# A change to a kernel

A Trainium2 kernel in raw Bass. Each change is traced through the code before it is run; then its result is given, and at the end why.

## The inputs

From the reference program:

~~~python
D_MODEL = 1024
BATCH = 1
SEQ = 256
DEPTH = 2
N_HEADS_MLA = 8
MLA_QK_NOPE = 64
MLA_QK_ROPE = 32
MLA_V = 64
MLA_Q_RANK = 768
MLA_KV_RANK = 256
MLA_QK = MLA_QK_NOPE + MLA_QK_ROPE
N_HEADS_SB = 8
SB_HEAD = 64
N_HEADS_MOBA = 8
MOBA_HEAD = 64
MOBA_BLOCK = 256
MOBA_TOPK = 3
MOBA_Q_CHUNK = 32
Q_BLOCK = 128
ROPE_THETA = 500000.0
PARTIAL_ROPE_DIM = MOBA_HEAD // 4
D_FF = 4 * D_MODEL
N_BRANCH = 3
EPS = 1e-6
NEG_INF = -1e30
W_MLA = N_HEADS_MLA * MLA_V
W_SB = N_HEADS_SB * SB_HEAD
W_MOBA = N_HEADS_MOBA * MOBA_HEAD
IN_SPLITS = (MLA_Q_RANK, MLA_KV_RANK, MLA_QK_ROPE, 3 * W_SB, 3 * W_MOBA, N_BRANCH * D_MODEL)
D_IN = sum(IN_SPLITS)
SPLIT_POINTS = [int(v) for v in np.cumsum(IN_SPLITS)[:-1]]
HEAD_DIM = 64
FOX_HEADS = 4
NSA_HEADS = 8
NSA_KV_GROUPS = 2
DIL_HEADS = 4
MIX_WIDTH = (FOX_HEADS + NSA_HEADS + DIL_HEADS) * HEAD_DIM
DIL_PATTERNS = ((128, 1), (512, 4), (2048, 16))
ROPE_DIM = HEAD_DIM // 4
CMP_BLOCK = 32
CMP_STRIDE = 16
CMP_HIDDEN = 4 * HEAD_DIM
def setup_inputs(seed=0):
    out = dict(first_inputs(seed))
    for name, value in second_inputs(seed + 1).items():
        if name != "x":
            out[name + "_2"] = value
    return out
def setup_inputs(seed=0):
    import zlib
    import numpy as np
    out = dict(_drawn_inputs(seed))
    spreads = {}
    factors = {'norm1_g': 4.941,
     'norm2_g': 2.817,
     'q_norm_g': 8.0,
     'kv_norm_g': 8.0,
     'b_nsa_gate_2': 22.605,
     'cmp_pos_k_2': 8.0,
     'conv_b_2': 5.143}
    for name, (base, spread) in spreads.items():
        noise = np.random.default_rng([zlib.crc32(name.encode()), seed]).standard_normal(out[name].shape)
        drawn = base * np.exp(spread * noise) if base else spread * noise
        out[name] = __import__('jax').numpy.asarray(drawn.astype(out[name].dtype))
    for name, factor in factors.items():
        out[name] = (out[name] * factor).astype(out[name].dtype)
    return out
~~~

## The kernel

This version passes the check below. Parts that the changes do not touch are left out, as marked.

~~~python
import contextlib
import itertools
import math
import numpy as np
import concourse.bass as bass
from concourse import mybir
F32 = mybir.dt.float32
F32R = mybir.dt.float32r
I32 = mybir.dt.int32
ACT = mybir.ActivationFunctionType
ALU = mybir.AluOpType
AX = mybir.AxisListType
P = 128
S, D, DEPTH = 256, 1024, 2
T = S // P
# ... lines 16 to 83 left out
    after = np.where(i[None, :] > i[:, None], 0.0, NEG)
# ... lines 85 to 88 left out
        seen = ends[None, :] <= t * P + i[:, None]
# ... lines 90 to 95 left out
def two_blocks(nc, x_in, c_in, positions, w_ada, b_ada, norm1_g, norm2_g, w_in, q_norm_g, w_uq,
# ... lines 97 to 101 left out
    with ctx:
# ... lines 103 to 120 left out
        wide = sb("wide", [P, T, D])
# ... lines 122 to 124 left out
        rowbc = sb("rowbc", [P, 2, D])
# ... lines 126 to 135 left out
        stat = sb("stat", [P, 24])
# ... lines 137 to 165 left out
        wideT = wide[:, :, :].rearrange("p t n -> p (t n)").rearrange("p (c s) -> p c s", s=S)
# ... lines 167 to 196 left out
        for_dve = Tiles("for_dve", banks[2:6])
        outputs = Tiles("outputs", banks[6:8])
# ... lines 199 to 208 left out
        out_stored = sem("out_stored")
        act_chain, dve_chain, pool_chain = sem("act_chain"), sem("dve_chain"), sem("pool_chain")
        pos_cast = sem("pos_cast")
        angles = sem("angles")
        sines = sem("sines")
        c_exp = sem("c_exp")
        c_ready = sem("c_ready")
        ada_used = sem("ada_used")
        ada_ready = sem("ada_ready")
        zeroed = sem("zeroed")
        squares = sem("squares")
        rstd_ready = sem("rstd_ready")
        scaled = sem("scaled")
        part_ready = sem("part_ready")
        evac_act = sem("evac_act")
        ready_dve = sem("ready_dve")
        merged = sem("merged")
        s_masked = sem("s_masked")
        s_exp = sem("s_exp")
        weights_ready = sem("weights_ready")
        p_ready = sem("p_ready")
        sb_log, sb_raw, sb_keep = sem("sb_log"), sem("sb_raw"), sem("sb_keep")
        sb_total, sb_masked, sb_ready = sem("sb_total"), sem("sb_masked"), sem("sb_ready")
        evac_dve = sem("evac_dve")
        gates_ready = sem("gates_ready")
        conv_done = sem("conv_done")
        attention_out, gates_tile0 = [], []
        hid_split = sem("hid_split")
        in_2_tile0 = []
        deep_tile0 = []
        hid_tile0 = []
        stick_tile0, conv_tile0 = [], []
        fox_in, fox_log, fox_lf = sem("fox_in"), sem("fox_log"), sem("fox_lf")
        nsa_in, nsa_exp = sem("nsa_in"), sem("nsa_exp")
        win_ready = sem("win_ready")
        pc_in, pc_exp, pc_out = sem("pc_in"), sem("pc_exp"), sem("pc_out")
        high_ready = sem("high_ready")
        low_ready = sem("low_ready")
        feat_high = sem("feat_high")
        feat_first, feat_last = sem("feat_first"), sem("feat_last")
        conv_base, silu_in, silu_out = sem("conv_base"), sem("silu_in"), sem("silu_out")
        PARTS1, PARTS2 = 8, 8
        def rows_of(w, n0, n1, c0, c1):
            return w[n0 * P:n1 * P, c0:c1].rearrange("(k p) n -> p k n", p=P)
        stream, split_units, plain_units, split_pieces, high_ring = [], [], [], [], []
        def piece(k, n, parts, reader="pe", split=False):
            return dict(k=k, n=n, parts=parts, reader=reader, split=split)
        def cols_piece(w, k0, k1, *cols, reader="pe", split=False):
            parts, at = [], 0
            for c0, c1 in cols:
                parts.append((slice(0, P), slice(0, k1 - k0), slice(at, at + c1 - c0), rows_of(w, k0, k1, c0, c1)))
# ... lines 260 to 265 left out
        def put(it, spare=None, later=False):
            u = len(stream)
            stream.append(it)
# ... lines 269 to 274 left out
            if it["split"]:
                q = len(split_pieces)
                split_pieces.append(it)
                if spare is None:
                    h = len(high_ring)
                    high_ring.append(it)
# ... lines 281 to 285 left out
        def plain(*pieces):
            plain_units.append(pieces)
# ... lines 288 to 290 left out
        def ada_piece():
            it = next(ada_of_layer)
            ada_pieces.append(it)
            put(it)
        def split(w, *cols, rows=(0, KD), per=2, beside=0, spare=None, later=False):
            pieces = [cols_piece(w, k0, k0 + per, *cols, split=True) for k0 in range(rows[0], rows[1], per)]
            split_units.append(pieces)
# ... lines 298 to 311 left out
        for l in range(LAYERS1):
# ... lines 313 to 318 left out
            layer1_at.append(len(stream))
# ... lines 320 to 341 left out
            ff1_at.append(len(stream))
# ... lines 343 to 348 left out
        for l in range(LAYERS2):
            layer2_at.append(len(stream))
# ... lines 351 to 353 left out
            for u in range(2):
                cols = slice(512 * u, 512 * u + 512)
                w = w_out_2[l]
                lo = FOX * HD
                lower = w[lo:lo + 4 * HD, cols].rearrange("(j p) n -> p j n", p=HD)
                upper = w[lo + 4 * HD:lo + 8 * HD, cols].rearrange("(j p) n -> p j n", p=HD)
                all_k, all_n = slice(0, 2), slice(0, 512)
                plain(cols_piece(w, 0, 2, (cols.start, cols.stop)),
                      *[piece(2, 512, [(slice(0, HD), all_k, all_n, lower[:, j:j + 2, :]),
                                       (slice(HD, P), all_k, all_n, upper[:, j:j + 2, :])]) for j in (0, 2)],
                      cols_piece(w, 6, 8, (cols.start, cols.stop)))
# ... lines 365 to 408 left out
        for j in range(DIL // 2):
            second_jobs.append(job([head(qz[:, 8 + h, :], flat(10 + j), proj2[:, :, DV + h * HD:DV + (h + 1) * HD])
# ... lines 411 to 413 left out
        for j in range(NSA // 2):
            for br, (vb, kt) in enumerate(((VS, 8), (VW, 9))):
                second_jobs.append(job([head(qz[:, 2 * j + g, :], flat(kt), proj2[:, :, vb + g * HD:vb + (g + 1) * HD],
# ... lines 417 to 420 left out
        LAST_PART = PARTS1 * LAYERS1 + (4 if LAYERS1 else 0) + PARTS2 * LAYERS2
# ... lines 422 to 425 left out
            def more(self, s, k=1):
                key = s.name
                self.n[key] = self.n.get(key, 0) + k
                self.eng.wait_ge(s, self.n[key])
        @block.sync
        def _(sp):
            def row_load(tile, r0, vec, told):
                sp.dma_start(prow[r0:r0 + vec.shape[0] // P, tile, :], vec.rearrange("(r p) -> r p", p=P)).then_inc(told, 16)
# ... lines 434 to 439 left out
            def load(u):
                it = stream[u]
                if u >= RAW:
                    last = stream[u - RAW]
                    sp.wait_ge(used_by[last["reader"]], last["turn"])
                for ps, ks, ns, src in it["parts"]:
                    sp.dma_start(it["raw"][ps, ks, ns], src).then_inc(w_loaded[it["slot"]], 16)
            def broadcast_rows(*rows):
                for a, row in enumerate(rows):
                    sp.dma_start(rowbc[:, a, :], row.partition_broadcast(P)).then_inc(bc_loaded, 16)
            row_load(0, 72, c_in[0], c_loaded)
            norm_rows(0, c_loaded)
            sp.dma_start(cst[:, 0:C_CAUS], table[:, 0:C_CAUS]).then_inc(const_loaded, 16)
            behind = 12
            for u in range(len(stream)):
                load(u)
                if u == 19:
                    norm_rows(1, rows_loaded)
                if u == 27:
                    sp.dma_start(cst[:, C_CAUS:], table[:, C_CAUS:]).then_inc(masks_loaded, 16)
                if u - behind in layer1_at:
                    l = layer1_at.index(u - behind)
                    if l:
                        sp.wait_ge(part_ready, PARTS1 * l)
                    broadcast_rows(b_ada[l, 2 * D:3 * D], b_ada[l, 5 * D:6 * D])
                if u - behind in ff1_at[-1:]:
                    sp.wait_ge(part_ready, PARTS1 * (LAYERS1 - 1) + 4)
                    broadcast_rows(final_norm_g)
                if u - behind in layer2_at:
                    l = layer2_at.index(u - behind)
# ... lines 470 to 479 stand in the diff
        @block.gpsimd
        def _(pool):
            seen = Seen(pool)
            chain = [0]
            def link(ins):
                chain[0] += 1
                ins.then_inc(pool_chain, 1)
                pool.wait_ge(pool_chain, chain[0])
            link(pool.memset(half[:, :], -0.5))
            def rstd(s0, width):
                seen.more(squares, T)
                link(pool.tensor_scalar(stat[:, s0:s0 + T], stat[:, s0:s0 + T], 1.0 / width, EPS, ALU.mult, ALU.add))
                pool.tensor_tensor(stat[:, s0 + T:s0 + 2 * T], stat[:, s0:s0 + T], half[:, 0:T], ALU.pow).then_inc(rstd_ready, 1)
            def rstd_parts(order):
                told = [0, 0]
                for t, hf in order:
                    seen.more(squares)
                    if hf == 0:
                        chain[0] += 1
                        told[t] = chain[0]
                        pool.tensor_scalar(stat[:, 4 + t:5 + t], stat[:, 2 * t:2 * t + 1], EPS, None, ALU.add).then_inc(pool_chain, 1)
                    else:
                        pool.wait_ge(pool_chain, told[t])
                        link(pool.tensor_tensor(stat[:, 6 + t:7 + t], stat[:, 2 * t + 1:2 * t + 2], stat[:, 4 + t:5 + t], ALU.add))
                        pool.tensor_tensor(stat[:, 8 + t:9 + t], stat[:, 6 + t:7 + t], half[:, 0:1], ALU.pow).then_inc(rstd_ready, 1)
            def softmax_heads(jobs):
                for i in range(2 * len(jobs)):
                    seen.more(weights_ready)
                    n = i % NSM
                    for t, a, z in ((0, 0, P), (1, P, 3 * P)):
                        ins = pool.tensor_tensor(sm[:, n, a:z], sm[:, n, a:z], rs[:, n, t:t + 1].to_broadcast([P, z - a]), ALU.mult)
# ... lines 511 to 530 left out
            for l in range(LAYERS2):
                pool.wait_ge(part_ready, x1 + PARTS2 * l)
# ... lines 533 to 538 left out
        def _(pe):
# ... lines 540 to 542 left out
            cut = iter(split_units)
            whole_units = iter(plain_units)
# ... lines 545 to 569 left out
            def flip_tile(ready, t):
                seen.more(ready)
                for j, r in enumerate((for_act, for_dve)):
                    b, _n = claim(r)
                    for c in range(4):
                        f = 4 * j + c
                        flip(b[:, c * P:(c + 1) * P], wide[:, t, f * P:(f + 1) * P], r.full if c == 3 else None)
# ... lines 577 to 588 left out
            def next_quarters():
                unit = next(cut)
                waited = set()
                def get(j):
                    if j not in waited:
                        waited.add(j)
# ... lines 595 to 601 left out
            def feature_parts(c, cols):
                return featT_r[:, c, cols], featL[:, c, cols]
            def tokens_by_quarters(rings):
                get, n = next_quarters()
                open_ = [claim(r)[0] for r in rings]
                for j in range(QUARTERS):
                    w = get(j)
                    for t in range(T):
                        for kk in range(2):
                            c = 2 * j + kk
                            features(c, [t])
                            three(open_[t][:, 0:n], feature_parts(c, slice(t * P, t * P + P)), (w[0][:, kk, :], w[1][:, kk, :]),
                                  c == 0, c == KD - 1, rings[t].full if c == KD - 1 else None)
                    owed.append((piece_used, 1))
            def tokens_by_tiles(r):
                get, n = next_quarters()
                for t in range(T):
                    b, _n = claim(r)
                    for j in range(QUARTERS):
                        w = get(j)
                        for kk in range(2):
                            c = 2 * j + kk
                            features(c, [t])
                            three(b[:, 0:n], feature_parts(c, slice(t * P, t * P + P)), (w[0][:, kk, :], w[1][:, kk, :]),
                                  c == 0, c == KD - 1, r.full if c == KD - 1 else None)
                        if t:
                            owed.append((piece_used, 1))
            def tokens_as_ready(second=None):
                get, n = next_quarters()
                for t, r in enumerate((outputs, for_dve)):
                    b, _n = claim(r)
                    for j in range(QUARTERS):
                        w = get(j)
                        for kk in range(2):
                            c = 2 * j + kk
                            features(c, [t])
                            three(b[:, 0:n], feature_parts(c, slice(t * P, t * P + P)), (w[0][:, kk, :], w[1][:, kk, :]),
# ... lines 639 to 641 left out
                        if t:
                            owed.append((piece_used, 1))
            def gate_quarters():
                for _ in range(4):
                    get, n = next_quarters()
                    for t in range(T):
                        b, _n = claim(outputs)
                        for j in range(QUARTERS):
                            w = get(j)
                            for kk in range(2):
                                c = 2 * j + kk
                                three(b[:, 0:n], feature_parts(c, slice(t * P, t * P + P)), (w[0][:, kk, :], w[1][:, kk, :]),
                                      c == 0, c == KD - 1, outputs.full if c == KD - 1 else None)
                            if t:
                                owed.append((piece_used, 1))
                            yield
            def some_quarters(quarters, n):
                for _ in range(n):
                    next(quarters)
            def channels(r, by_quarters):
                get, n = next_quarters()
                both = slice(0, S)
# ... lines 664 to 669 left out
                for j, tiles in steps:
                    w = get(j)
                    for i in tiles:
                        if open_[i] is None:
                            open_[i] = claim(r)[0]
                        for f in range(2):
                            cols = slice((2 * i + f) * P, (2 * i + f + 1) * P)
                            for kk in range(2):
                                c = 2 * j + kk
                                features(c, range(T))
                                a, b = (w[0][:, kk, cols], w[1][:, kk, cols]), feature_parts(c, both)
                                three(open_[i][:, f * S:(f + 1) * S], a, b, c == 0 and f == 0, c == KD - 1,
                                      r.full if f and c == KD - 1 else None)
                    if 1 in tiles:
                        owed.append((piece_used, 1))
            def linear(rings, src):
                pieces = next(whole_units)
                k, n = sum(it["k"] for it in pieces), pieces[0]["n"]
                for t, r in enumerate(rings):
                    b, _n = claim(r)
                    c = 0
                    for it in pieces:
# ... lines 692 to 696 left out
                        if t == len(rings) - 1:
                            owed.append((piece_used, 1))
            def linear_pair(src, ready, flip_after):
                units = [next(whole_units) for _ in range(2)]
                k = sum(it["k"] for it in units[0])
                for t, r in enumerate((for_dve, outputs)):
                    for u, pieces in enumerate(units):
                        b, _n = claim(r)
                        c = 0
                        for i, it in enumerate(pieces):
# ... lines 707 to 713 left out
                            if t:
                                owed.append((piece_used, 1))
            def linear_deep(chunks):
                owner = [for_dve, for_dve, outputs, outputs]
                deep_tile0.append((made[id(for_dve)], made[id(outputs)]))
                open_ = [claim(r)[0] for r in owner]
                for c0 in range(0, chunks, 4):
# ... lines 721 to 726 left out
                    for i, kk in steps:
                        t, cols = i // 2, slice(i % 2 * 512, i % 2 * 512 + 512)
# ... lines 729 to 731 left out
                        three(open_[i][:, :], h, (w[0][:, 0, cols], w[1][:, 0, cols]), c0 + kk == 0, last,
                              owner[i].full if last else None)
                        if i == 3:
                            owed.append((piece_used, 1))
# ... lines 736 to 783 left out
            def stick_heads(before_sums, behind_sums):
                zb = {}
                stick_tile0.append(made[id(for_dve)])
# ... lines 787 to 837 left out
            def modulation_here(pieces, between=None):
                b, _n = claim(outputs)
                for j, it in enumerate(pieces):
# ... lines 841 to 848 left out
                    owed.append((piece_used, 1))
            seen.more(zeroed)
            for l in range(LAYERS1):
# ... lines 852 to 888 left out
                gates_tile0.append(made[id(outputs)])
# ... lines 890 to 900 left out
                hid_tile0.append(made[id(for_act)])
# ... lines 902 to 906 left out
            for l in range(LAYERS2):
                flip_tile(scaled, 0)
                tokens_as_ready(scaled)
                in_2_tile0.append(made[id(for_act)])
# ... lines 911 to 928 left out
                pieces = next(whole_units)
                for c in range(16):
# ... lines 931 to 935 left out
                    if c % 4 == 3:
                        owed.append((piece_used, 2))
# ... lines 938 to 977 left out
                attention_out.append(made[id(outputs)])
                pe.wait_ge(outputs.read, made[id(outputs)])
                deep_tile0.append((made[id(for_dve)], made[id(outputs)]))
                linear_pair(lambda c, t: oT[:, c, t * P:(t + 1) * P], scaled, (1, 1))
                flip_tile(scaled, 1)
                conv_tile0.append(made[id(for_dve)])
# ... lines 984 to 987 left out
        def _(act):
            seen = Seen(act)
            chain, got, sums_done = [0], [0], [0]
            def link(ins):
                chain[0] += 1
                ins.then_inc(act_chain, 1)
                act.wait_ge(act_chain, chain[0])
# ... lines 995 to 999 left out
            def read(ins):
                ins.then_inc(for_act.read, 1)
            def copy_out(dst, src):
                read(act.activation(dst, src, ACT.Copy))
            cut = iter(split_pieces)
            def highs(n):
                for _ in range(n):
                    it = next(cut)
# ... lines 1008 to 1012 left out
            def sums(src, s0, width):
                for t in range(T):
                    act.wait_ge(squares, sums_done[0])
                    act.activation(scratch[:, 0:width], src[:, t, :], ACT.Square, accum_out=stat[:, s0 + t:s0 + t + 1]).then_inc(squares, 1)
                    sums_done[0] += 1
            IN_TURN = [(0, 0), (0, 1), (1, 0), (1, 1)]
            BY_HALVES = [(0, 0), (1, 0), (0, 1), (1, 1)]
            def square(src, t, hf):
                n = sums_done[0]
                if n >= 2:
                    act.wait_ge(squares, n - 1)
                act.activation(scratch[:, n % 2 * 512:n % 2 * 512 + 512], src, ACT.Square, scale=ROOT,
                               accum_out=stat[:, 2 * t + hf:2 * t + hf + 1]).then_inc(squares, 1)
                sums_done[0] += 1
            def square_parts(*order, wait=True):
                for t, hf in order:
                    if wait:
                        seen.more(part_ready)
                    square(x[:, t, hf * 512:hf * 512 + 512], t, hf)
            def square_banks(tile0, *order):
                for t, hf in order:
                    r = (for_dve, outputs)[t]
                    n = tile0[t] + hf
                    act.wait_ge(r.full, n + 1)
                    square(r.banks[n % len(r.banks)][:, :], t, hf)
            def high_features(t):
                cols = slice(t * P, (t + 1) * P)
                act.wait_ge(for_act.read, got[0])
                act.activation(featT_r[:, 0:4, cols], featF[:, 0:4, cols], ACT.Copy).then_inc(feat_high, 1)
            def features_out(gain=None, shift=None, parts=False, tiles=range(T)):
                for t in tiles:
                    b = tile()
                    if gain is None:
                        copy_out(featF[:, 0:4, t * P:(t + 1) * P], b[:, :].rearrange("p (c s) -> p c s", c=4))
                        if parts:
                            high_features(t)
                        continue
                    for f in range(4):
                        kw = dict(scale=gain[:, f:f + 1])
                        if shift is not None:
                            kw["bias"] = shift[:, f:f + 1]
                        dst = featF[:, f, :] if parts else lat(f)
                        ins = act.activation(dst[:, t * P:(t + 1) * P], b[:, f * P:(f + 1) * P],
                                             ACT.Identity if shift is not None else ACT.Copy, **kw)
                    read(ins)
                    if parts:
                        high_features(t)
            def turns_out(items):
                for j in range(0, len(items), 4):
# ... lines 1062 to 1066 left out
            def softmax_heads(jobs, beside=None):
                for i in range(len(jobs) + 2):
                    if beside is not None:
                        beside(i)
                    if i < len(jobs):
                        for e in range(2):
                            n = (2 * i + e) % NSM
                            seen.more(s_masked)
                            for t, cols in enumerate((slice(0, P), slice(P, 3 * P))):
                                ins = act.activation(sm[:, n, cols], sm[:, n, cols], ACT.Exp, scale=jobs[i]["scale"],
# ... lines 1077 to 1098 left out
            def columns_out(tiles, rows):
# ... lines 1100 to 1103 left out
                act.sem_inc(for_act.read, 1)
                act.sem_inc(c_exp, 1)
# ... lines 1106 to 1138 left out
            for l in range(LAYERS1):
# ... lines 1140 to 1162 left out
                act.sem_inc(evac_act, 1)
# ... lines 1164 to 1179 left out
                act.sem_inc(evac_act, 1)
# ... lines 1181 to 1217 left out
            for l in range(LAYERS2):
# ... lines 1219 to 1226 left out
                act.sem_inc(evac_act, 1)
# ... lines 1228 to 1308 left out
        def _(dve):
# ... lines 1310 to 1312 left out
            def link(ins):
                chain[0] += 1
                ins.then_inc(dve_chain, 1)
                dve.wait_ge(dve_chain, chain[0])
# ... lines 1317 to 1321 left out
            def read(r, ins):
                ins.then_inc(r.read, 1)
            def stored(r):
                dve.wait_ge(r.read, got[id(r)])
            def scale_tokens(tiles=range(T)):
                for t in tiles:
                    seen.more(rstd_ready)
                    dve.tensor_scalar(wide[:, t, :], x[:, t, :], stat[:, 8 + t:9 + t], None, ALU.mult).then_inc(scaled, 1)
            cut = iter(split_units)
# ... lines 1331 to 1333 left out
            def split_unit(between=None):
                for j, it in enumerate(next(cut)):
# ... lines 1336 to 1339 left out
            def first_quarters(n):
                if n and not begun:
                    begun.extend(next(cut))
# ... lines 1343 to 1351 left out
            def split_tokens(t):
                cols = slice(t * P, (t + 1) * P)
                link(dve.tensor_copy(featT_r[:, 4:8, cols], featF[:, 4:8, cols]))
                seen.more(feat_high)
                dve.tensor_tensor(featL[:, 0:4, cols], featF[:, 0:4, cols], featT_r[:, 0:4, cols].bitcast(F32),
                                  ALU.subtract).then_inc(feat_first, 1)
                dve.tensor_tensor(featL[:, 4:8, cols], featF[:, 4:8, cols], featT_r[:, 4:8, cols].bitcast(F32),
                                  ALU.subtract).then_inc(feat_last, 1)
            def features_out(gain=None, shift=None, parts=False, tiles=range(T)):
                for t in tiles:
                    cols = slice(t * P, (t + 1) * P)
                    b = tile(for_dve)
                    for f in range(4, 8):
                        src, dst = b[:, (f - 4) * P:(f - 3) * P], featF[:, f, cols] if parts else lat(f)[:, cols]
                        if gain is None:
                            src, dst = b[:, :].rearrange("p (c s) -> p c s", c=4), featF[:, 4:8, cols]
                            ins = dve.tensor_copy(dst, src)
                            break
                        if shift is None:
                            ins = dve.tensor_scalar(dst, src, gain[:, f:f + 1], None, ALU.mult)
                        else:
                            ins = dve.tensor_scalar(dst, src, gain[:, f:f + 1], shift[:, f:f + 1], ALU.mult, ALU.add)
                    read(for_dve, ins)
                    if parts:
                        stored(for_dve)
                        split_tokens(t)
            def turns_out(items):
                for j in range(2, len(items), 4):
                    b = tile(for_dve)
                    for i, it in enumerate(items[j:j + 2]):
                        for r0, r1, dst in it["dst"]:
                            ins = dve.tensor_scalar(dst[r0:r1, :], b[r0:r1, i * S:(i + 1) * S], it["scale"], None, ALU.mult)
                    read(for_dve, ins)
            ada_steps = iter(ada_pieces)
            ada_done = [0]
            def ada_step():
                it, n = next(ada_steps), ada_done[0]
# ... lines 1389 to 1391 left out
                for kk in range(2):
                    c = 2 * j + kk
                    row, by = it["raw"][:, kk, :], c_act[:, c:c + 1]
                    if c == 0:
                        link(dve.tensor_scalar(acc, row, by, None, ALU.mult))
                    else:
                        link(dve.scalar_tensor_tensor(out=acc, in0=row, scalar=by, in1=acc, op0=ALU.mult, op1=ALU.add))
                dve.sem_inc(ada_used, 1)
                if j == 3:
                    dve.sem_inc(ada_ready, 1)
            def some_steps(n):
                return lambda j: ada_step() if n == 4 or n == 2 and j % 2 else None
            def modulation_out(l, u, r=for_dve):
                b = tile(r)
                v, hf = u // 2, u % 2
                if v % 3 == 2:
                    dst = rowbc[:, v // 3, hf * 512:hf * 512 + 512]
                    read(r, dve.tensor_tensor(dst, b[:, :], dst, ALU.add))
                    return
                at = 16 * (v // 3) + 8 * (v % 3) + 4 * hf
                link(dve.tensor_tensor(mod[:, at:at + 4], b[:, 0:4], pcol[:, l, 24 + 4 * u:28 + 4 * u], ALU.add))
                dve.sem_inc(r.read, 1)
                if v % 3 == 1:
                    g = pcol[:, l, 8 * (v // 3) + 4 * hf:8 * (v // 3) + 4 * hf + 4]
                    link(dve.scalar_tensor_tensor(out=mod[:, at:at + 4], in0=mod[:, at:at + 4], scalar=1.0, in1=g,
                                                  op0=ALU.add, op1=ALU.mult))
                    if hf and r is for_dve:
                        dve.sem_inc(evac_dve, 1)
            def rope(x1, x2, table0, width, dims):
# ... lines 1421 to 1431 left out
                dve.tensor_tensor(scratch(0), x1, cos, ALU.mult)
                dve.tensor_tensor(scratch(1), x2, sin, ALU.mult)
                dve.tensor_tensor(scratch(2), x1, sin, ALU.mult)
                link(dve.tensor_tensor(scratch(3), x2, cos, ALU.mult))
                dve.tensor_tensor(x1, scratch(0), scratch(1), ALU.subtract)
                link(dve.tensor_tensor(x2, scratch(2), scratch(3), ALU.add))
            def gates_out():
                n = next(gate_cols)
# ... lines 1440 to 1443 left out
            def softmax_heads(jobs, beside=None, fill=None):
                both = ((0, 0, P), (1, P, 3 * P))
                for i in range(len(jobs) + 4):
                    if beside is not None:
                        beside(i)
                    if i < len(jobs):
                        j = jobs[i]
                        for e in range(2):
                            n = (2 * i + e) % NSM
                            b = tile(for_dve)
                            for t, a, z in both:
                                ins = dve.tensor_tensor_reduce(out=sm[:, n, a:z], in0=b[:, a:z],
                                                               in1=cst[:, j["mask"] + a:j["mask"] + z],
                                                               scale=1.0, scalar=-3e38, op0=ALU.add, op1=ALU.max,
                                                               accum_out=mx[:, n, t:t + 1])
                            link(ins)
                            dve.sem_inc(for_dve.read, 1)
                            dve.tensor_scalar(mx[:, n, :], mx[:, n, :], -j["scale"], None, ALU.mult).then_inc(s_masked, 1)
                    if 1 <= i < len(jobs) + 1:
                        j = jobs[i - 1]
                        for e in range(2):
                            n = (2 * (i - 1) + e) % NSM
                            seen.more(s_exp)
                            if j["weight"]:
                                for t, a, z in both:
                                    ins = dve.tensor_tensor_reduce(out=sm[:, n, a:z], in0=sm[:, n, a:z],
                                                                   in1=cst[:, C_DW + a:C_DW + z],
                                                                   scale=1.0, scalar=0.0, op0=ALU.mult, op1=ALU.add,
# ... lines 1472 to 1475 left out
                            if gate is not None:
                                g = gn[:, 1, :].rearrange("p (t n) -> p t n", t=T)[:, :, gate]
                                link(dve.tensor_tensor(rs[:, n, :], rs[:, n, :], g, ALU.mult))
                            dve.sem_inc(weights_ready, 1)
# ... lines 1480 to 1485 left out
            def stick_heads(beside, fill):
                z = {}
                for i in range(NH // 2 + 3):
# ... lines 1489 to 1491 left out
                    if i < NH // 2:
                        for h in (2 * i, 2 * i + 1):
                            z[h] = tile(for_dve)
                            seen.more(sb_log)
                            dve.scalar_tensor_tensor(out=sm[:, h % NSM, :], in0=z[h][:, 0:3 * P], scalar=0.0,
                                                     in1=pT[:, h % NPT, :], op0=ALU.max, op1=ALU.add).then_inc(sb_raw, 1)
                    if 1 <= i < NH // 2 + 1:
                        for h in (2 * i - 2, 2 * i - 1):
                            seen.more(sb_total)
                            link(dve.tensor_tensor(sm[:, h % NSM, :], z[h][:, 0:3 * P], cst[:, C_SMASK:C_SMASK + 3 * P], ALU.add))
                            dve.sem_inc(for_dve.read, 1)
                            dve.sem_inc(sb_masked, 1)
# ... lines 1504 to 1506 left out
            def late_parameters():
                b = tile(for_dve)
                link(dve.tensor_copy(posc[:, :], b[:, 0:4]))
                dve.sem_inc(for_dve.read, 1)
                for t in range(T):
                    dve.tensor_scalar(trig[:, 2, 32 * t:32 * t + 24], cst[:, C_INV:C_INV + 24], posc[:, t:t + 1], None, ALU.mult)
                    link(dve.tensor_scalar(trig[:, 2, 32 * t + 24:32 * t + 32], cst[:, C_INV + 24:C_INV + 32],
                                           posc[:, 2 + t:3 + t], None, ALU.mult))
                turnsn = tiny[:, 16:80]
                for a, ahead in ((1, 0.0), (0, 0.25)):
                    link(dve.tensor_scalar(turnsn, trig[:, 2, :], 1 / TWO_PI, ahead, ALU.mult, ALU.add))
                    link(dve.tensor_scalar(turnsn, turnsn, ROUNDER, None, ALU.add))
                    link(dve.tensor_scalar(turnsn, turnsn, -ROUNDER, None, ALU.add))
                    link(dve.scalar_tensor_tensor(out=trig[:, a, :], in0=turnsn, scalar=-PI_A, in1=trig[:, 2, :], op0=ALU.mult, op1=ALU.add))
                    for part in (PI_B, PI_C):
                        link(dve.scalar_tensor_tensor(out=trig[:, a, :], in0=turnsn, scalar=-part, in1=trig[:, a, :], op0=ALU.mult, op1=ALU.add))
                    if ahead:
                        link(dve.tensor_scalar(trig[:, a, :], trig[:, a, :], TWO_PI * ahead, None, ALU.add))
                    link(dve.tensor_scalar(trig[:, a, :], trig[:, a, :], PI_SAFE, -PI_SAFE, ALU.min, ALU.max))
                dve.sem_inc(angles, 1)
# ... lines 1527 to 1534 left out
            link(dve.tensor_scalar(c_tmp, c_tmp, 1.0, None, ALU.add))
            link(dve.reciprocal(c_tmp, c_tmp))
            link(dve.tensor_tensor(c_act, c_tmp, pcol[:, 0, 72:80], ALU.mult))
            dve.sem_inc(c_ready, 1)
            def gated(l, g, k, r, t, hf):
                b = tile(r)
                cols = slice(hf * 512, hf * 512 + 512)
                tm = wide[:, 1, 512 * (k % 2):512 * (k % 2) + 512]
                read(r, dve.tensor_tensor(tm, b[:, :], rowbc[:, g, cols], ALU.mult))
                stored(r)
                dve.tensor_tensor(x[:, t, cols], x[:, t, cols], tm, ALU.add).then_inc(part_ready, 1)
            def final_norm(t):
                seen.more(rstd_ready)
                for hf in range(2):
                    cols = slice(hf * 512, hf * 512 + 512)
                    dve.scalar_tensor_tensor(out=x[:, t, cols], in0=x[:, t, cols], scalar=stat[:, 8 + t:9 + t],
                                             in1=rowbc[:, 0, cols], op0=ALU.mult, op1=ALU.mult).then_inc(part_ready, 1)
            for l in range(LAYERS1):
                gain, shift = mod[:, 8:16], mod[:, 0:8]
                if l == 0:
                    for half_ in range(2):
# ... lines 1556 to 1562 left out
                        dve.sem_inc(evac_dve, 1)
# ... lines 1564 to 1578 left out
                for u in range(9):
# ... lines 1580 to 1589 left out
                    if u == 8:
                        stored(outputs)
                        stored(for_dve)
                        dve.sem_inc(evac_dve, 1)
# ... lines 1594 to 1601 left out
                seen.more(rstd_ready, 2)
                for t in range(T):
                    dve.tensor_scalar(wide[:, t, 0:QR], proj[:, t, 0:QR], stat[:, 14 + t:15 + t], None, ALU.mult)
                    dve.tensor_scalar(wide[:, t, QR:D], proj[:, t, QR:QR + KVR], stat[:, 18 + t:19 + t], None, ALU.mult)\
# ... lines 1606 to 1626 left out
                stored(for_dve)
# ... lines 1628 to 1630 left out
                dve.sem_inc(ready_dve, 1)
                gate_cols = iter([gates[:, t, u * 512:(u + 1) * 512] for u in range(2, 6) for t in range(T)])
# ... lines 1633 to 1644 left out
                for br in range(3):
# ... lines 1646 to 1650 left out
                    for t, hf in halves:
# ... lines 1652 to 1654 left out
                        dst = wide[:, t, hf * 512:hf * 512 + 512]
                        if br == 0:
                            read(r, dve.tensor_tensor(dst, b[:, :], g, ALU.mult))
# ... lines 1658 to 1663 left out
                        read(r, dve.tensor_tensor(tm, b[:, :], g, ALU.mult))
                        stored(r)
                        link(dve.tensor_tensor(dst, dst, tm, ALU.add))
# ... lines 1667 to 1673 left out
                        if br == 2 and hf:
                            dve.sem_inc(merged, 1)
# ... lines 1676 to 1683 left out
                features_out(mod[:, 24:32], mod[:, 16:24], True)
                first_quarters(2)
                def hidden(g):
                    split_hidden(4 * g, FF1 // P, for_act.read, hid_tile0[l] + 2 * g + 2)
                for u in range(8):
                    if u == 7:
                        hidden(0)
                    split_unit(some_steps(FF_STEPS[l][u]))
                    if u in FF_OUT[l]:
                        modulation_out(*FF_OUT[l][u])
                for g in range(1, 8):
                    split_unit(lambda j: hidden(g) if j == 0 else None)
                split_unit()
            for k, (r, t, hf) in enumerate(((for_dve, 0, 0), (for_dve, 0, 1), (outputs, 1, 0))):
                gated(LAYERS1 - 1, 1, k, r, t, hf)
            seen.more(bc_loaded, 16)
            final_norm(0)
            gated(LAYERS1 - 1, 1, 3, outputs, 1, 1)
            scale_tokens([0])
            final_norm(1)
# ... lines 1704 to 1719 stand in the diff
                    stored(outputs)
                    stored(for_dve)
                    dve.wait_ge(for_act.read, in_2_tile0[l] + n - 1)
                for u in range(6):
                    if u < 5:
                        split_unit()
                    if u == 2:
                        stored_units(2)
                        dve.tensor_tensor(fv(0), proj2[:, :, FG:FG + FOX],
                                          small[:, l, 0:FOX].unsqueeze(1).to_broadcast([P, T, FOX]), ALU.add).then_inc(fox_in, 1)
                        for t in range(T):
                            heads = lambda c0: proj2[:, t, c0:c0 + FOX * HD].rearrange("p (h e) -> p h e", e=HD)
                            dve.tensor_scalar(faug[:, t, 0, :, 0:HD], heads(FQ), 1 / math.sqrt(HD), None, ALU.mult)
                            dve.tensor_copy(faug[:, t, 1, :, 0:HD], heads(FK))
                            dve.memset(faug[:, t, 0, :, HD + 1], 1.0)
                            dve.memset(faug[:, t, 1, :, HD], 1.0)
                    if u == 3:
                        stored_units(3)
                        v = proj2[:, :, NQ:NQ + NSA * HD].rearrange("p t (h e) -> p t h e", e=HD)
                        rope(v[:, :, :, 0:8], v[:, :, :, 8:16], 24, 8, (0, T, NSA))
# ... lines 1740 to 1743 left out
                    if u == 5:
# ... lines 1745 to 1749 left out
                        dve.tensor_tensor(gn[:, 0, :].rearrange("p (t n) -> p t n", t=T), proj2[:, :, NG:NG + 3 * NSA],
                                          small[:, l, FOX:].unsqueeze(1).to_broadcast([P, T, 3 * NSA]), ALU.add).then_inc(nsa_in, 1)
# ... lines 1752 to 1756 left out
                stored(for_dve)
# ... lines 1758 to 1760 left out
                dve.sem_inc(ready_dve, 1)
# ... lines 1762 to 1767 left out
                link(dve.tensor_scalar(faug[:, :, 1, :, HD + 1], sums_, -1.0, None, ALU.mult))
                dve.sem_inc(for_dve.read, 1)
                dve.sem_inc(ready_dve, 1)
                b = tile(for_dve)
                src = b[:, :].rearrange("p (a s) -> p a s", a=2)
                for g in range(GRP):
                    rows = slice(HD * g, HD * g + HD)
# ... lines 1775 to 1777 left out
                dve.sem_inc(for_dve.read, 1)
                for a in range(2):
                    for g in range(GRP):
                        for ch in range(2):
                            win = U[:, a, g, :].rearrange("p (n r) -> p r n", r=CMP_ST)[:, 0:CMP_ST:2, ch:ch + NCMP]
                            pos = pcol[:, 4 + l, 88 + 16 * a + 8 * ch:88 + 16 * a + 8 * ch + 8]
                            ins = dve.tensor_tensor(awin[:, a, 8 * ch:8 * ch + 8, g * NCMP:(g + 1) * NCMP], win,
                                                    pos.unsqueeze(2).to_broadcast([P, 8, NCMP]), ALU.add)
# ... lines 1786 to 1788 left out
                link(dve.tensor_scalar(gn[:, 1, :], gn[:, 1, :], 1.0, None, ALU.add))
                link(dve.reciprocal(gn[:, 1, :], gn[:, 1, :]))
                turns_out(fox_turns)
                def compressed(i):
# ... lines 1793 to 1795 left out
                        .to_broadcast([P, T, NSA, NCMP])
                    if i == 2:
                        for g in range(GRP):
                            b = tile(for_dve)
                            for t in range(T):
                                n = NSA // 2 * NCMP
                                ins = dve.tensor_scalar(pc[:, t, 4 * g:4 * g + 4, :].rearrange("p h n -> p (h n)"),
                                                        b[:, t * n:(t + 1) * n], 1 / math.sqrt(HD), None, ALU.mult)
                            read(for_dve, ins)
                        stored(for_dve)
                        link(dve.tensor_tensor(pc, pc, mask_of(C_CADD), ALU.add))
                        link(dve.tensor_reduce(pcs, pc, axis=AX.X, op=ALU.max))
                        dve.tensor_tensor(pc, pc, wide_of(pcs), ALU.subtract).then_inc(pc_in, 1)
                    elif i == 4:
                        seen.more(pc_exp)
                        link(dve.tensor_tensor(pc2, pc2, mask_of(C_CMASK), ALU.mult))
                        link(dve.tensor_reduce(pcs, pc2, axis=AX.X, op=ALU.add))
                        link(dve.tensor_scalar(pcs, pcs, 1e-30, None, ALU.max))
                        link(dve.reciprocal(pcs, pcs))
                        link(dve.tensor_tensor(pcs, pcs, gc, ALU.mult))
                        dve.tensor_tensor(pc, pc2, wide_of(pcs), ALU.mult).then_inc(pc_out, 1)
# ... lines 1817 to 1827 stand in the diff
                    split_hidden(4 * g, CH, conv_done, CH // 2 * l + min(2 * g + 2, CH // 2))
                w0c, w1c = pcol[:, 2 + l, 0:44], pcol[:, 2 + l, 44:88]
                for j in range(CH // 2 + 1):
                    if j < CH // 2 - 1:
                        split_unit()
                    if j == CH // 2 - 1:
                        hidden(0)
                        first_quarters(3)
                    if j == CH // 2:
                        first_quarters(1)
                    if j < CH // 2:
                        for hf in range(2):
                            b = tile(for_dve)
                            seen.more(conv_base)
                            for f in range(2):
                                ch = hf * CH + 2 * j + f
                                dst = cv[:, j % 2, hf, f * S:(f + 1) * S]
                                link(dve.scalar_tensor_tensor(out=dst[:, 1:S], in0=b[:, f * S:(f + 1) * S - 1], scalar=w1c[:, ch:ch + 1],
                                                              in1=dst[:, 1:S], op0=ALU.mult, op1=ALU.add))
                                link(dve.scalar_tensor_tensor(out=dst[:, 2:S], in0=b[:, f * S:(f + 1) * S - 2], scalar=w0c[:, ch:ch + 1],
                                                              in1=dst[:, 2:S], op0=ALU.mult, op1=ALU.add))
                            dve.sem_inc(for_dve.read, 1)
                            if hf == 0:
                                dve.sem_inc(silu_in, 1)
                    if j >= 1:
                        m = (j - 1) % 2
                        seen.more(silu_out)
                        dst = hidT[:, 2 * (j - 1):2 * j, :].rearrange("p c s -> p (c s)")
                        dve.tensor_tensor(dst, cv[:, m, 0, :], cv[:, m, 1, :], ALU.mult).then_inc(conv_done, 1)
# ... lines 1857 to 1869 stand in the diff
    return nc
NAMES = ["x", "c", "positions", "w_ada", "b_ada", "norm1_g", "norm2_g", "w_in", "q_norm_g", "w_uq",
         "kv_norm_g", "w_ukv", "w_o_mla", "w_o_sb", "w_o_moba", "w_out", "w_ff1", "w_ff2", "final_norm_g",
         "positions_2", "attn_pre_norm_2", "attn_post_norm_2", "ffn_pre_norm_2", "ffn_post_norm_2",
         "w_in_2", "b_forget_2", "b_nsa_gate_2", "cmp_pos_k_2", "cmp_w1_k_2", "cmp_w2_k_2", "cmp_pos_v_2",
         "cmp_w1_v_2", "cmp_w2_v_2", "w_out_2", "w_up_2", "conv_w_2", "conv_b_2", "w_down_2"]
def kernel(**inputs):
    import concourse.bacc as bacc
    from concourse.bass_utils import run_bass_kernel_spmd
    nc = bacc.Bacc("TRN2", target_bir_lowering=False, num_devices=1, dynamic_dma_scratch_size=1024)
    arrays, args = {}, []
    for name in NAMES:
        a = np.ascontiguousarray(inputs[name])
        arrays[f"in_{name}"] = a
        args.append(nc.dram_tensor(f"in_{name}", a.shape, mybir.dt.from_np(a.dtype), kind="ExternalInput").ap())
    table = constants()
    arrays["table"] = table
    args.append(nc.dram_tensor("table", table.shape, F32, kind="ExternalInput").ap())
    args.append(nc.dram_tensor("out_0", (1, S, D), F32, kind="ExternalOutput").ap())
    two_blocks(nc, *args)
    r = run_bass_kernel_spmd(nc, [arrays], core_ids=[0])
    return r.results[0]["out_0"]
~~~

## The check

Each version is built for the chip and then run in the instruction-level simulator with its race detector on. The run must end, and the outputs must be finite and agree with the reference within bounds. A version can fail by a data race, a semaphore race, a deadlock, NaN or inf, wrong values, a read of memory that it has not written, or a refusal by the build. The simulator fills memory that was never written with NaN and refuses most reads of bytes that still belong to an earlier tile.

## Change 1, to the kernel above

~~~diff
--- before.py
+++ after.py
@@ -470,10 +470,11 @@
                     if x1 + l:
                         sp.wait_ge(part_ready, x1 + PARTS2 * l)
                     broadcast_rows(attn_post[l], ffn_post[l])
-            for t in range(T):
-                sp.wait_ge(part_ready, LAST_PART - 2 * (T - 1 - t))
-                sp.dma_start(out[0][t * P:(t + 1) * P, :], x[:, t, :]).then_inc(out_stored, 16)
-            sp.wait_ge(out_stored, 16 * T)
+            for n in range(2 * T):
+                t, cols = n // 2, slice(n % 2 * 512, n % 2 * 512 + 512)
+                sp.wait_ge(part_ready, LAST_PART - (2 * T - 1 - n))
+                sp.dma_start(out[0][t * P:(t + 1) * P, cols], x[:, t, cols]).then_inc(out_stored, 16)
+            sp.wait_ge(out_stored, 16 * 2 * T)
         N_LATE = 16 * (8 * DEPTH + 2)
         LATE_AT = 2
         N_POOL_ROWS = 16 * 4 * DEPTH
@@ -1704,16 +1705,20 @@
             features_out(pcol[:, 2, 88:96], None, True, [0])
             scale_tokens([1])
             features_out(pcol[:, 2, 88:96], None, True, [1])
-            def normed(g, t):
-                seen.more(rstd_ready)
+            def products(g, t):
                 r = (for_dve, outputs)[t]
                 for hf in range(2):
                     b = tile(r)
                     cols = slice(hf * 512, hf * 512 + 512)
-                    read(r, dve.scalar_tensor_tensor(out=wide[:, t, cols], in0=b[:, :], scalar=stat[:, 8 + t:9 + t],
-                                                     in1=rowbc[:, g, cols], op0=ALU.mult, op1=ALU.mult))
-                    stored(r)
-                    dve.tensor_tensor(x[:, t, cols], x[:, t, cols], wide[:, t, cols], ALU.add).then_inc(part_ready, 1)
+                    ins = dve.tensor_tensor(wide[:, t, cols], b[:, :], rowbc[:, g, cols], ALU.mult)
+                link(ins)
+            def normed(t):
+                seen.more(rstd_ready)
+                dve.sem_inc((for_dve, outputs)[t].read, 2)
+                for hf in range(2):
+                    cols = slice(hf * 512, hf * 512 + 512)
+                    dve.scalar_tensor_tensor(out=x[:, t, cols], in0=wide[:, t, cols], scalar=stat[:, 8 + t:9 + t],
+                                             in1=x[:, t, cols], op0=ALU.mult, op1=ALU.add).then_inc(part_ready, 1)
             for l in range(LAYERS2):
                 fv = lambda a: fox[:, a, :].rearrange("p (t h) -> p t h", t=T)
                 def stored_units(n):
@@ -1817,11 +1822,13 @@
                 softmax_heads(second_jobs, compressed)
                 first_quarters(2)
                 seen.more(bc_loaded, 32)
-                normed(0, 0)
+                products(0, 0)
+                normed(0)
                 scale_tokens([0])
                 first_quarters(2)
                 features_out(pcol[:, 2 + l, 96:104], None, True, [0])
-                normed(0, 1)
+                products(0, 1)
+                normed(1)
                 scale_tokens([1])
                 features_out(pcol[:, 2 + l, 96:104], None, True, [1])
                 def hidden(g):
@@ -1857,13 +1864,17 @@
                 for g in range(1, (CH + 3) // 4):
                     split_unit(lambda j: hidden(g) if j == 0 else None)
                 if l + 1 == LAYERS2:
-                    normed(1, 0)
-                    normed(1, 1)
+                    products(1, 0)
+                    normed(0)
+                    products(1, 1)
+                    normed(1)
                     continue
                 split_unit()
-                normed(1, 0)
+                products(1, 0)
+                normed(0)
                 scale_tokens([0])
-                normed(1, 1)
+                products(1, 1)
+                normed(1)
                 features_out(pcol[:, 3 + l, 88:96], None, True, [0])
                 scale_tokens([1])
                 features_out(pcol[:, 3 + l, 88:96], None, True, [1])
~~~

### Trace

1. The diff, hunk by hunk.
   - SP tail: the output leaves in four half-row DMAs of `x[:, t, cols]`; `part_ready` thresholds and the `out_stored` total change.
   - `normed` is split. `products(g, t)` has DVE read two PSUM banks of `for_dve` or `outputs` with `rowbc`, writing `wide[:, t, :]`. `normed(t)` waits `rstd_ready`, adds 2 to the ring's `read`, and updates `x`.
   - After attention: `products(0, t)` precedes `normed(t)`.
   - After the feed-forward, both the last-layer branch and the other: `products(1, t)` precedes `normed(t)`.

2. SP tail. With T = 2, n = 0..3 gives t, cols = (0, 0:512), (0, 512:1024), (1, 0:512), (1, 512:1024). The thresholds `LAST_PART - (2 * T - 1 - n)` are LAST-3, LAST-2, LAST-1, LAST. In the last layer the final four increments are `normed(0)` hf 0 and 1, then `normed(1)` hf 0 and 1, all from DVE in that order. PARTS2 = 8 still equals two groups × two tiles × two halves. Each store therefore follows the write of its own half. `out_stored` climbs to 4 × 16 = 64, and the only wait is for 16 * 2 * T = 64. Sharing one semaphore over four DMAs is harmless, because only the full sum is awaited. Closed.

3. Ring accounting in `products`. Does a second `tile(r)` without a `read` between them starve PE? `linear_pair` claims two `for_dve` tiles, then two `outputs` tiles. `for_dve` has banks 2..5 and `outputs` banks 6..7, so two outstanding tiles fit either ring. Before `linear_pair`, `pe.wait_ge(outputs.read, made[id(outputs)])` shows both output banks free. A flip of tile 0 claims `for_dve` again, but `normed(0)` raises `for_dve.read` by 2 before `scale_tokens([0])`, which the flip waits for. The deep case opens all four banks at once, two in each ring. No cycle appears: rstd needs ACT's squares, and those wait for `r.full`, not for `r.read`.

4. Release of the banks. Can PE overwrite a bank that ACT still squares? `dve.sem_inc((for_dve, outputs)[t].read, 2)` stands after `seen.more(rstd_ready)`. Pool increments that only after `seen.more(squares)` for both halves, which ACT increments on completion. DVE's own reads are covered by `link(ins)` on the later product; the pair runs in order on one engine. Two tiles taken, two reads given: `stored(for_dve)` in `features_out` still balances.

5. `wide` and `x`. `normed` reads `wide[:, t, cols]` after the link, so the Trainium skill's warning that same-engine read-after-write needs a semaphore is met. `scale_tokens([0])` overwrites `wide[:, 0, :]` only after part_ready, squares of x and another rstd. PE's earlier flip of `wide[:, t, :]` ends with `for_dve` flips that DVE's `features_out` consumed before reaching here. `out` equals `in1` elementwise on x, same pattern. Both SBUF inputs start at partition 0, so the quadrant hang does not apply. The arithmetic, (bank·rowbc)·rstd + x, equals the old one up to rounding.

6. `stat` and `rowbc`. `stat[:, 8 + t]` is rewritten by Pool only after both halves of x are squared, which needs both `part_ready` increments of `normed(t)`. The sequence of `seen.more(rstd_ready)` is unchanged: normed 0, scale 0, normed 1, scale 1. `rowbc` reads follow `seen.more(bc_loaded, 32)`, and the next broadcast waits for `x1 + PARTS2 * l` parts, all after the products. Closed.

7. The PSUM reads themselves. What orders DVE's product reads against ACT's squares of the same banks? ACT runs
   `act.wait_ge(r.full, n + 1)`
   `square(r.banks[n % len(r.banks)][:, :], t, hf)`
   with r = `(for_dve, outputs)[t]` and n = `tile0[t] + hf`. The `tile0` lists come from `deep_tile0`, which records `made` just before `linear_pair` and before the deep product. These are exactly the tiles `products` takes: same ring, same number, same bank, all 128 partitions and all 512 columns.

8. In the old text `normed` began with `seen.more(rstd_ready)` before `tile(r)`. That carried ACT square → `squares` → Pool pow → `rstd_ready` → DVE bank read. The new `products` has no such wait; the body of `tile` is left out, but its visible use is to hand over the next full tile of the ring. First trip: t = 0, hf = 0, PE raises `for_dve.full`; ACT begins its 512-column Square of that bank while DVE begins its 512-column product of it. Nothing orders the two. For hf = 1 the same holds for the next bank; for t = 1 it holds for the hf = 1 bank, one of banks 6 and 7. The `rstd_ready` wait now comes after both product reads, too late to separate them.

9. Is read against read harmless? For plain memory it would be. For PSUM the Trainium skill's PSUM page says two engines on one bank × quadrant at once collide, ScalarE-read with VectorE-read included, and that colliding readers mostly get wrong data without arbitration. The other shared banks in the printed DVE code are ordered by a handoff: `stick_heads` takes `seen.more(sb_log)` and the convolution takes `seen.more(conv_base)` before the DVE read. Those waits show the kernel otherwise keeps such pairs apart.

10. Weighing. Counts, releases, `wide`, `x` and the stores close. The one open access is `b[:, :]` in `products` against ACT's `square` of the same bank, released by the same `full` increment and unordered in every layer, first after attention. Finite results could still agree if read pairs are not reported, which is the main route to a pass. The forecast is a PSUM bank conflict between ACT and DVE at `products(0, 0)`.

Verdict before the run: it fails with a data race (chance of passing: 36 in 100).

### Result

The version failed with a data race.

~~~text
PsumBankConflict: PSUM bank conflict (core 0): Activation READ(bank3) and the earlier DVE READ(bank3) both use PSUM bank 3, partitions 0-31, and nothing orders them: the earlier instruction is DVE instruction #1430 and engine Activation is only synchronized with DVE instructions through #1427.
Prior Instruction I-17779 : DVE TensorTensor wait:S[for_dve_full]>=202 out=[dt.float32@wide_set:[[2048, 128], [1, 512]]] in=[dt.float32@bank3_set:[[512, 128], [1, 512]], dt.float32@rowbc_set:[[2048, 128], [1, 512]]] op=AluOpType.mult 
Current Instruction I-13900 : ACT Activation wait:S[squares]>=31 out=[dt.float32@sm_set:[[2304, 128], [1, 512]], dt.float32@stat_set:[[24, 128], [1, 1]]] in=[dt.float32@bank3_set:[[512, 128], [1, 512]], 0, 0.03125, 0] func=ActivationFunctionType.Square  update:S[squares]++1
~~~

## Trying a fix

Step 8 found this fault. The message's DVE TensorTensor (I-17779, #1430, `for_dve_full` >= 202) is the `hf = 1` product on bank 3; I-13900 is ACT's Square there, synchronized only through DVE #1427. Each product must wait for the completed square of its own bank, but not for `rstd_ready`; `products` serves all tiles and layers.

~~~diff
--- before.py
+++ after.py
@@ -239,4 +239,5 @@
         hid_tile0 = []
         stick_tile0, conv_tile0 = [], []
+        bank_squared = {}
         fox_in, fox_log, fox_lf = sem("fox_in"), sem("fox_log"), sem("fox_lf")
         nsa_in, nsa_exp = sem("nsa_in"), sem("nsa_exp")
@@ -1037,4 +1038,5 @@
                     act.wait_ge(r.full, n + 1)
                     square(r.banks[n % len(r.banks)][:, :], t, hf)
+                    bank_squared[id(r), n + 1] = sums_done[0]
             def high_features(t):
                 cols = slice(t * P, (t + 1) * P)
@@ -1711,4 +1713,5 @@
                     b = tile(r)
                     cols = slice(hf * 512, hf * 512 + 512)
+                    dve.wait_ge(squares, bank_squared[id(r), got[id(r)]])
                     ins = dve.tensor_tensor(wide[:, t, cols], b[:, :], rowbc[:, g, cols], ALU.mult)
                 link(ins)
~~~

ACT records the `squares` total that completes each bank, and DVE waits for it before its read, so the two reads cannot overlap. Pool already waits on the same counts, and a bank's square itself waits only for `full` and earlier squares, so a cycle is not likely. The risks are the left-out body of `tile`, where `got` very likely equals the tile number, and a hazard on `wide` that the old `rstd_ready` wait had covered. Both look small. Chance of passing: 86 in 100.

The patched version passed the check.

The run confirms that the waits order the reported pair; it was not run on a chip. The patch cures the fault and does not put the products back behind `rstd_ready`: each waits for the square of its own bank and, since `squares` is a running count, for every square before it. The cause's "is the `hf = 1` product" is not supported: bank 3 alone does not give the half, because the ring of four banks need not start a pair at bank 2. The message's `squares` >= 31 points to `hf = 0`. In `square` it means n = 32. If each of two first-block layers makes 12 squares, and the final norm and the first norm of the second block make 4 each, 32 squares come before it, so it is the first square after attention. That count leans on left-out lines. The forecast guessed at `tile`; the passing run bears that guess out. No other printed place needs mending.

## Why change 1 failed

The rule comes from the message and the Trainium skill's PSUM page alike: two engines on one bank × quadrant collide, ScalarE read against VectorE read included. Before the change, `seen.more(rstd_ready)` at the head of `normed` kept each bank read in `normed` behind ACT's squares of that tile.

The PSUM page measured such pairs as `PSUM_COLLISION` with mostly wrong reads, so on a chip the reads would likely return wrong data if they overlap. Not run.

The trace in hindsight. The forecast was right about the kind of fault. Step 8 decided it, and step 9 correctly took read against read as a collision; both hold.

The result settles the doubt in step 10, whether read pairs are reported: they are. The count of squares given above fits the forecast's place, `products(0, 0)` in the first layer, but it leans on left-out lines. The further pairs of steps 8 and 10 (the other half, t = 1, every layer) stay unconfirmed, since the message reports one pair. The patched version orders all of them in one helper, so its pass does not tell which of them would have been reported.

Steps 7 and 8 leaned on left-out lines, the calls of `square_banks` and the body of `tile`. The patched version looks up each count by ring and tile number, and its build and pass bear out that the two engines take the same tiles. Step 9's `sb_log` and `conv_base` handoffs still lean on left-out ACT lines.

To carry over. When a PSUM read is moved ahead of a semaphore wait, check whether that wait also separated it from another engine's access to the same bank and quadrant. There, two reads by ScalarE and VectorE need ordering just as a read and a write do.
